# A change to a kernel

A Trainium2 kernel in raw Bass. Each change is traced through the code before it is run; then its result is given, and at the end why.

## The inputs

From the reference program:

~~~python
D_MODEL = 1024
BATCH = 1
SEQ = 2048
DEPTH = 1
DEC_BATCH = 1
DEC_SEQ = 256
PAST_LEN = 128
D_MIX = D_MODEL
D_HYENA = D_MIX // 2
HYENA_GROUPS = 8
HYENA_ORDER = 2
SHORT_CONV = 3
FILTER_BANDS = 16
FILTER_EMB = 1 + 2 * FILTER_BANDS
FILTER_HIDDEN = 64
N_DIR = 2
DECAY_MIN = -math.log(1e-2) / 1.5
DECAY_MAX = -math.log(1e-2) / 0.3
DECAY_SHIFT = 0.05
N_HEADS = 8
QK_NOPE = 64
QK_ROPE = 32
QK_HEAD = QK_NOPE + QK_ROPE
V_HEAD = 64
D_ATTN = N_HEADS * V_HEAD
Q_LORA = 256
KV_LORA = 128
ROPE_THETA = 10000.0
Q_BLOCK = 128
N_EXPERTS = 16
EC_CAPACITY = 2
D_EXPERT = 512
EPS = 1e-6
COL_HYENA = (HYENA_ORDER + 1) * D_HYENA
COL_Q = COL_HYENA + Q_LORA
COL_KV = COL_Q + KV_LORA
D_IN = COL_KV + QK_ROPE
kernel_name = "hymba_hyena_mla_ec_encoder"
~~~

The reference program's inputs, by name, type and shape:

~~~text
x_prompt: float32 [1, 2048, 1024]
x_sample: float32 [1, 256, 1024]
attn_norm: float32 [1, 1024]
w_in: float32 [1, 1024, 1952]
conv_w: float32 [1, 3, 1536]
conv_b: float32 [1, 1536]
filt_w1: float32 [1, 33, 64]
filt_b1: float32 [1, 64]
filt_w2: float32 [1, 64, 64]
filt_b2: float32 [1, 64]
filt_w3: float32 [1, 64, 2048]
filt_freq: float32 [1, 64]
filt_decay: float32 [1, 2, 2, 512]
hyena_bias: float32 [1, 2, 512]
q_a_norm: float32 [1, 256]
w_uq: float32 [1, 256, 768]
kv_a_norm: float32 [1, 128]
w_ukv: float32 [1, 128, 1024]
q_norm: float32 [1, 96]
k_norm: float32 [1, 96]
out_norm: float32 [1, 1024]
w_out: float32 [1, 1024, 1024]
mlp_norm: float32 [1, 1024]
w_router: float32 [1, 1024, 16]
w_gate: float32 [1, 16, 1024, 512]
w_up: float32 [1, 16, 1024, 512]
w_down: float32 [1, 16, 512, 1024]
~~~

## The kernel

This version passes the check below. Parts that the changes do not touch are left out, as marked.

~~~python
import math
from contextlib import ExitStack
import numpy as np
import concourse.bass as bass
from concourse import mybir
F32, F16, BF16 = mybir.dt.float32, mybir.dt.float16, mybir.dt.bfloat16
I32, U32 = mybir.dt.int32, mybir.dt.uint32
ALU = mybir.AluOpType
ACT = mybir.ActivationFunctionType
AX = mybir.AxisListType
P = 128
D = 1024
# ... lines 13 to 15 left out
NT = T // P
# ... lines 17 to 21 left out
NH, ND, QH, VH = 8, 64, 96, 64
# ... lines 23 to 26 left out
CAPS = tuple(2 * n // E_N for n in GROUPS)
def dft_tables(L):
# ... lines 29 to 32 left out
    k1 = np.where(q == 1, N1 // 2, q // 2)
    imag = (q > 1) & (q % 2 == 1)
    t1 = np.arange(T1)
    ang = 2 * np.pi * np.outer(t1, k1) / N1
# ... lines 37 to 39 left out
    last = np.zeros((2, J // 2, N1, J, T1))
# ... lines 41 to 95 left out
def in_pairs(eng, n, step):
    step(0, 0)
    step(1, 1)
    if n > 2:
        with eng.Fori(1, n // 2) as i:
# ... lines 101 to 123 left out
def copy_rows(eng, tile, ap, i, sem, store=False):
# ... lines 125 to 127 left out
    for m in range(n):
        part, whole = (tile, here) if g else (tile[m * P // n:(m + 1) * P // n, :], here[m])
        eng.dma_start(*((whole, part) if store else (part, whole))).then_inc(sem, 16)
# ... lines 131 to 133 left out
def project(nc, io):
# ... lines 135 to 138 left out
    NB = len(BLOCKS)
# ... lines 140 to 144 left out
    with ExitStack() as ctx:
# ... lines 146 to 169 left out
        def view(region, at, shape):
# ... lines 171 to 175 left out
            return flat.rearrange(f"p ({' '.join(names)}) -> p {' '.join(names)}",
# ... lines 177 to 218 left out
        block = ctx.enter_context(nc.Block())
        def x_rows(t):
            return io["x_sample"][0] if t >= NTP else io["x_prompt"][0]
        def load_chunk(eng, n):
            eng.dma_start(wch[n % 2][:, :, :], io["w_in"][0, :, n * P:(n + 1) * P].rearrange("(k p) f -> p k f", p=P)
                          ).then_inc(wch_in[n % 2], 16)
        @block.sync
        def _(sp):
# ... lines 227 to 233 left out
            for half in range(2):
                f, h = slice(half * FEAT, (half + 1) * FEAT), slice(half * FH, (half + 1) * FH)
# ... lines 236 to 260 left out
            for n in range(NCH + 2):
# ... lines 262 to 264 left out
                if n >= 2:
                    sp.wait_ge(z_moved, NB * (n - 2) + 5)
                    sp.dma_start(io["Z"][NTP:, :, (n - 2) * P:(n - 1) * P].rearrange("i p c -> p i c"), zst[:, NTP:, :]
                                 ).then_inc(z_out[1], 16)
                if 1 <= n <= NCH:
                    sp.wait_ge(z_moved, NB * (n - 1) + 4)
                    sp.dma_start(io["Z"][0:NTP, :, (n - 1) * P:n * P].rearrange("i p c -> p i c"), zst[:, 0:NTP, :]
# ... lines 272 to 277 left out
        def _(pool):
# ... lines 279 to 293 left out
            def root_heads(m):
                for g in range(2):
                    heads = slice(NH * g, NH * g + NH)
# ... lines 297 to 310 left out
        def _(act):
# ... lines 312 to 361 left out
            def move_z(q):
# ... lines 363 to 366 left out
                tiles = slice(4 * at, min(4 * at + 4, NT))
# ... lines 368 to 406 left out
            for n in range(SLOTS + 6):
# ... lines 408 to 417 left out
                elif n % 3 == 1 and m < NT:
                    move_q(m)
                elif n % 3 == 2:
# ... lines 421 to 429 left out
        def _(pe):
# ... lines 431 to 515 left out
            for n in range(SLOTS + 6):
# ... lines 517 to 526 left out
                elif n % 3 == 1 and m < NT:
                    make_q(m)
                elif n % 3 == 2:
# ... lines 530 to 534 left out
        def _(dve):
# ... lines 536 to 559 left out
            def fold(n):
                at = F_STEPS * n + len(FCH) + 2
                for m, part in enumerate(TWO_PI):
                    dve.wait_ge(f_chain, at + m)
                    dve.scalar_tensor_tensor(arg, turns, -part, arg, ALU.mult, ALU.add).then_inc(f_chain, 1)
# ... lines 565 to 571 left out
            def size_gains():
# ... lines 573 to 579 left out
                dve.reciprocal(size[:, 0, :], size_in[:, :]).then_inc(sized, 1)
# ... lines 581 to 615 left out
                                      ).then_inc(conv, 1)
                    for m in (1, 2):
                        dve.wait_ge(conv, 6 * ch + 3 * g + m)
                        dve.scalar_tensor_tensor(out, u[:, m * T1[g]:m * T1[g] + n], taps[:, m, ch:ch + 1], out,
                                                 ALU.mult, ALU.add).then_inc(conv, 1)
            def norm_c(m):
                dve.wait_ge(have_rc, 1 + 2 * m // NT)
                if m >= 2:
                    dve.wait_ge(c_turned, m - 1)
                dve.tensor_scalar(cn[:, m % 2, 0:QL], c[:, m, 0:QL], rc[:, m, 0:1], None, ALU.mult)
                dve.tensor_scalar(cn[:, m % 2, QL:], c[:, m, QL:QL + KVL], rc[:, m, 1:2], None, ALU.mult).then_inc(c_normed, 1)
            def share_rope(m):
                if m == 0:
                    dve.wait_ge(u_done, 1)
                if m >= 2:
                    dve.wait_ge(heads_turned, 4 * m - 4)
                dve.tensor_copy(qk[m % 2][:, NH:, ND:], c[:, m, QL + KVL:].unsqueeze(1).to_broadcast([P, NH, RD])
                                ).then_inc(rope_moved, 1)
            def add_squares(m):
                dve.wait_ge(heads_sq, m + 1)
                if m:
                    dve.wait_ge(with_eps2, 2 * m)
                for g in range(2):
                    heads = slice(NH * g, NH * g + NH)
                    dve.tensor_reduce(ss[:, heads], sq[:, heads, :], AX.X, ALU.add).then_inc(summed, 1)
            def norm_heads(m):
                xh = qk[m % 2]
                turn = xh[:, :, ND:]
                half = RD // 2
                for g in range(2):
                    part = xh[:, NH * g:NH * g + NH, :]
                    dve.wait_ge(have_rh, 2 * m + g + 1)
                    dve.tensor_tensor(part, part, rh[:, NH * g:NH * g + NH].unsqueeze(2).to_broadcast([P, NH, QH]), ALU.mult
                                      ).then_inc(chain, 1)
                    dve.wait_ge(chain, 7 * m + 2 * g + 1)
                    dve.tensor_tensor(part, part, gain[:, g, :].unsqueeze(1).to_broadcast([P, NH, QH]), ALU.mult
                                      ).then_inc(chain, 1)
                dve.wait_ge(chain, 7 * m + 4)
                cos, nsin, sin = (rope[:, m, n0:n1].unsqueeze(1).to_broadcast([P, H2, n1 - n0])
                                  for n0, n1 in ((0, RD), (RD, RD + half), (RD + half, 2 * RD)))
                dve.tensor_tensor(ra, turn, cos, ALU.mult).then_inc(chain, 1)
                dve.tensor_tensor(rb[:, :, 0:half], turn[:, :, half:], nsin, ALU.mult).then_inc(chain, 1)
                dve.tensor_tensor(rb[:, :, half:], turn[:, :, 0:half], sin, ALU.mult).then_inc(chain, 1)
                dve.wait_ge(chain, 7 * m + 7)
                dve.tensor_tensor(turn, ra, rb, ALU.add).then_inc(roped, 1)
            dve.wait_ge(scaled, 5)
            norm_c(0)
            for n in range(SLOTS + 1):
                m = n // 3
                if n % 3 == 0 and 1 <= m < NT + 1:
                    add_squares(m - 1)
                if n and n % NB == 0:
                    convolve(n // NB - 1)
                if n % 3 == 1:
                    if m < NT:
                        share_rope(m)
                    if 1 <= m < NT + 1:
                        norm_heads(m - 1)
                if n % 3 == 2 and m + 1 < NT:
                    norm_c(m + 1)
MAX_UNIT = 32.0
def mixers(nc, io):
    with nc.sbuf_tensor("z", [P, NT, CH], F32) as z:
        attend(nc, io, z)
        clear_semaphores(nc)
        hyena(nc, io, z)
def attend(nc, io, z):
    L, LS = GROUPS
    QB = 512
    NQ, KT, QT = L // QB, L // P, L // P
    NS = NQ * KT
    LAG = 3
    AHEAD = 2
    LEAD = KT + 8
    CW = 512
    NC = L // CW
    TQ = QB // P
    VC = 1 + 3 * VH
    VC2 = 1 + 2 * VH
    SPLITS, V_SPLITS = 4 * NC, 8
# ... lines 696 to 708 stand in the diff
        def ps(name, shape):
            return ctx.enter_context(nc.psum_tensor("at_" + name, shape, F32))
        sem = semaphores(nc, ctx, "at_")
        eye = sb("eye", [P, P])
        q, k, v = sb("q", [QH, L]), sb("k", [QH, L]), sb("v", [P, KT, VH])
        q1 = [sb(f"q1{b}", [QH + 1, L], F16) for b in range(2)]
        k1 = [sb(f"k1{b}", [QH + 1, L], F16) for b in range(2)]
        q2 = [sb(f"q2{b}", [QH, L], F16) for b in range(2)]
        k2 = [sb(f"k2{b}", [QH, L], F16) for b in range(2)]
        vv = [sb(f"vv{b}", [P, KT, VC], BF16) for b in range(2)]
        zero = sb("zero", [P, 1])
        scale = sb("scale", [P, 1])
        vr = sb("vr", [P, KT, VH])
        mxs = sb("mxs", [P, TQ, NC])
        mx = sb("mx", [P, TQ])
        nmx = sb("nmx", [TQ, P], F16)
        pf = sb("pf", [P, 4, QB])
        p1 = [sb(f"p1{r}", [P, QB], F16) for r in range(4)]
        p2 = [sb(f"p2{r}", [P, QB], F16) for r in range(4)]
        rec = sb("rec", [P, 2, TQ])
        osum = sb("osum", [P, 2, TQ, VH])
        o = sb("o", [P, 2, QT, VH])
        pM = [ps(f"pM{r}", [P, 512]) for r in range(2)]
        pS = [ps(f"pS{r}", [P, 512]) for r in range(2)]
        pO = [ps(f"pO{r}", [P, 2, 512]) for r in range(2)]
        consts, ready = sem("consts"), sem("ready")
        qk_in, v_in, split, v_split = sem("qk_in"), sem("v_in"), sem("split"), sem("v_split")
        slot_made, max_ready, max_turned, max_moved, max_in = (
            sem("slot_made"), sem("max_ready"), sem("max_turned"), sem("max_moved"), sem("max_in"))
        p_free, pS_free, o_free, pM_free = sem("p_free"), sem("pS_free"), sem("o_free"), sem("pM_free")
        s_made, own_done, others_done = sem("s_made"), sem("own_done"), sem("others_done")
        inverted = sem("inverted")
        o_stored = [sem(f"o_stored{b}") for b in range(2)]
        z_in = sem("z_in")
        block = ctx.enter_context(nc.Block())
        def first(h):
# ... lines 745 to 758 stand in the diff
                return h, b, qb, at
            if not short(h + 1):
                return h + 1, 1 - b, qb - NQ, at
            block, at = divmod(n + LEAD - NS, len(short_slots_in))
            return (NH, 0, block, at) if block < NQ else None
        def slots_of(h, at):
            return short_slots_in[at] if short(h) else slots_in[at]
        def last_in(h):
            return len(short_slots_in) - 1 if short(h) else KT - 1
        def slots_before(h, qb):
            return NS * h + (2 if short(h) else KT) * qb
        def rest(eng, h, n):
            r = n % 4
            eng.wait_ge(p_free, NS * h + n + 1)
            eng.wait_ge(pS_free, NS * h + n + 3)
            eng.tensor_tensor(p2[r][:, :], pf[:, r, :], p1[r][:, :], ALU.subtract).then_inc(
                own_done if n in own else others_done, 1)
        def rest_ahead(eng, mine, h, n):
            steps = NSS if short(h) else NS
            if n + AHEAD < steps:
                if n + AHEAD in mine:
                    rest(eng, h, n + AHEAD)
            elif not short(h) and n + AHEAD - NS in mine:
                rest(eng, h + 1, n + AHEAD - NS)
        @block.sync
        def _(sp):
            def load(h):
                sp.dma_start(k[:, :], io["QK"][h + NH, :, 0:L]).then_inc(qk_in, 16)
                sp.dma_start(q[:, :], io["QK"][h, :, 0:L]).then_inc(qk_in, 16)
                sp.dma_start(v[:, :, :], io["V"][0:L, h, :].rearrange("(k p) d -> p k d", p=P)).then_inc(v_in, 16)
            def load_short():
                for x, heads in ((k, slice(NH, 2 * NH)), (q, slice(0, NH))):
                    sp.dma_start(x[:, :].rearrange("d (h t) -> d h t", h=NH), io["QK"][heads, :, L:].rearrange("h d t -> d h t")
                                 ).then_inc(qk_in, 16)
                sp.dma_start(v[:, :, :].rearrange("p (k h) d -> p k h d", k=KS),
                             io["V"][L:, :, :].rearrange("(k p) h d -> p k h d", p=P)).then_inc(v_in, 16)
            def load_when_split(h):
                sp.wait_ge(split, SPLITS * h)
                sp.wait_ge(v_split, V_SPLITS * h)
                load_short() if short(h) else load(h)
            def put_max(h, b, qb):
                sp.wait_ge(max_moved, NQ * h + qb + 1)
                sp.dma_start(q1[b][QH:QH + 1, qb * QB:(qb + 1) * QB], nmx[:, :]).then_inc(max_in, 16)
            def store(h, b):
                sp.wait_ge(o_free, NQ * h + NQ + 2)
                sp.dma_start(io["YA"][0:L, h * VH:(h + 1) * VH].rearrange("(k p) d -> p k d", p=P), o[:, b, :, :]
                             ).then_inc(o_stored[b], 16)
            def store_short():
                sp.wait_ge(o_free, NQ * NH + NQ + 2)
                sp.dma_start(io["YA"][L:, :].rearrange("(k p) c -> p k c", p=P),
                             o[:, 0, :, :].rearrange("p (k h) d -> p k (h d)", k=KS)).then_inc(o_stored[0], 16)
            load(0)
            sp.dma_start(eye[:, :], io["tab_eye"]).then_inc(consts, 16)
            sp.dma_start(scale[:, :], io["S"]).then_inc(consts, 16)
            load_when_split(1)
            put_max(0, 0, 0)
            for h in range(NH):
# ... lines 816 to 826 stand in the diff
            store(NH - 1, 1)
# ... lines 828 to 833 stand in the diff
            pool.wait_ge(ready, 1)
            for b in range(2):
                pool.memset(k1[b][QH:QH + 1, :], MAX_UNIT).then_inc(ready, 1)
                pool.wait_ge(ready, 2 * b + 2)
                pool.memset(vv[b][:, :, 0:1], 1.0).then_inc(ready, 1)
                pool.wait_ge(ready, 2 * b + 3)
            def split_v(h, b, m):
                step, half = divmod(m, 2)
                tiles = slice(half * KT // 2, (half + 1) * KT // 2)
                parts = vv[b][:, tiles, 1:].rearrange("p k (s d) -> p s k d", s=3)
                pool.wait_ge(v_split, V_SPLITS * h + m - 1) if m >= 2 else pool.wait_ge(v_in, 16 * h + 16)
                nil = zero[:, :].unsqueeze(2).to_broadcast([P, KT // 2, VH])
                if step == 0:
                    ins = pool.tensor_tensor(parts[:, 0, :, :], v[:, tiles, :], nil, ALU.add)
                elif step == 1:
                    ins = pool.tensor_tensor(vr[:, tiles, :], v[:, tiles, :], parts[:, 0, :, :], ALU.subtract)
                elif step == 2:
                    ins = pool.tensor_tensor(parts[:, 1, :, :], vr[:, tiles, :], nil, ALU.add)
                else:
                    ins = pool.tensor_tensor(parts[:, 2, :, :], vr[:, tiles, :], parts[:, 1, :, :], ALU.subtract)
                ins.then_inc(v_split, 1)
            def head(h, b):
                for n in range(NS):
                    rest_ahead(pool, others, h, n)
                    if n in v_split_at:
                        if n == v_split_at[0]:
                            pool.wait_ge(p_free, NS * h + 4)
                        split_v(h + 1, 1 - b, v_split_at.index(n))
# ... lines 862 to 886 stand in the diff
            pe.wait_ge(consts, 32)
# ... lines 888 to 894 stand in the diff
                if short(h):
                    at = (2 * qb + j) * LS
                    for t in range(KS):
                        last = pe.matmul(pM[j % 2][:, t * LS:(t + 1) * LS], q1[b][0:QH, at + t * P:at + (t + 1) * P],
                                         k1[b][0:QH, at:at + LS], start=True, stop=True)
                    last.then_inc(slot_made, 1)
                    return
                tile, at = qb * TQ + j // NC, (j % NC) * CW
                pe.matmul(pM[j % 2][:, :], q1[b][0:QH, tile * P:(tile + 1) * P], k1[b][0:QH, at:at + CW],
                          start=True, stop=True).then_inc(slot_made, 1)
            def lead(h, b, qb, at):
                for j in slots_of(h, at):
                    slot(h, b, qb, j)
                if at == last_in(h):
                    pe.wait_ge(max_ready, NQ * h + qb + 1)
# ... lines 910 to 917 stand in the diff
                pairs = [(slice(kt * P, (kt + 1) * P), slice(qb * QB, (qb + 1) * QB), slice(0, QB))]
                if short(h):
                    pairs = [(slice(x * LS + kt * P, x * LS + (kt + 1) * P), slice(x * LS, (x + 1) * LS),
                              slice(x % 2 * LS, (x % 2 + 1) * LS)) for x in (2 * qb, 2 * qb + 1)]
                for keys, queries, cols in pairs:
                    out = pS[n % 2][:, cols]
                    pe.matmul(out, k1[b][:, keys], q1[b][:, queries], start=True, stop=False)
                    pe.matmul(out, k1[b][0:QH, keys], q2[b][:, queries], start=False, stop=False)
                    last = pe.matmul(out, k2[b][:, keys], q1[b][0:QH, queries], start=False, stop=True)
                last.then_inc(s_made, 1)
            def values(h, b, n):
                r = n % 4
                tiles = KS if short(h) else KT
                qb, kt = divmod(n, tiles)
                if n in own:
                    pe.wait_ge(own_done, len(own) * h + own.index(n) + 1)
                else:
                    pe.wait_ge(others_done, len(others) * h + others.index(n) + 1)
                if n == 0:
                    pe.wait_ge(v_split, V_SPLITS * h + V_SPLITS)
                if kt == 0:
                    pe.wait_ge(o_free, NQ * h + qb + 1)
                for t in range(TQ):
                    of_v = kt * NH + 2 * qb + t // KS if short(h) else kt
                    for part, cols in ((p1, VC), (p2, VC2)):
                        last = pe.matmul(pO[qb % 2][:, t // 2, (t % 2) * VC:(t % 2) * VC + cols],
                                         part[r][:, t * P:(t + 1) * P], vv[b][:, of_v, 0:cols],
                                         start=(kt == 0 and t % 2 == 0 and part is p1), stop=(kt == tiles - 1),
                                         skip_group_check=True)
                last.then_inc(p_free, 1)
            def head(h, b):
                for n in range(NS):
                    if n + LAG < NS:
                        scores(h, b, n + LAG)
                    else:
                        scores(h + 1, 1 - b, n + LAG - NS)
                    values(h, b, n)
                    ahead = leading(h, b, n)
                    if ahead:
                        lead(*ahead)
            for n in range(-LEAD, 0):
# ... lines 959 to 965 stand in the diff
                values(NH, 0, n)
        @block.vector
        def _(dve):
# ... lines 969 to 982 stand in the diff
                dve.wait_ge(slot_made, J + 1)
                if j == 0 and not (first(h) and qb == 0):
                    dve.wait_ge(max_ready, NQ * h + qb)
                if short(h):
                    dve.tensor_reduce(mxs[:, KS * j:KS * j + KS, 0], pM[j % 2][:, :].rearrange("p (t k) -> p t k", t=KS), AX.X,
                                      ALU.max).then_inc(pM_free, 1)
                    return
                dve.tensor_reduce(mxs[:, j // NC, j % NC:j % NC + 1], pM[j % 2][:, :], AX.X, ALU.max).then_inc(pM_free, 1)
            def join(h, qb):
                block = NQ * h + qb
                dve.wait_ge(pM_free, slots_before(h, qb + 1) + 2)
                if not (first(h) and qb == 0):
                    dve.wait_ge(max_turned, block)
                if short(h):
# ... lines 997 to 1002 stand in the diff
                dve.tensor_scalar(nmx[:, :], pM[0][0:TQ, 0:P], -1.0 / MAX_UNIT, None, ALU.mult).then_inc(max_moved, 1)
# ... lines 1004 to 1022 stand in the diff
                if short(h):
                    out = o[:, b, :, :].rearrange("p (k h) d -> p h k d", k=KS)[:, 2 * qb:2 * qb + 2]
                    sums, recs = (x.rearrange("p (h k) d -> p h k d", k=KS) for x in (sums, recs))
                dve.tensor_tensor(out, sums, recs, ALU.mult).then_inc(o_free, 1)
            def head(h, b):
                for n in range(NS):
                    rest_ahead(dve, own, h, n)
# ... lines 1030 to 1050 stand in the diff
                    normalise(NH - 1, 1, NQ - 1)
                elif n >= KS and n % KS:
                    normalise(NH, 0, n // KS - 1)
            normalise(NH, 0, NQ - 1)
def hyena(nc, io, z):
    with ExitStack() as ctx:
        def sb(name, shape, dt=F32):
            return ctx.enter_context(nc.sbuf_tensor(f"hy_{name}", shape, dt))
        s = {"norm": sb("norm", [P, 2, 2, DH]),
             "hidden": sb("hidden", [2 * FH, T]),
             "z": z,
             "first": sb("first", [P, 2, 2, P]), "last": sb("last", [P, 2, 2, P]), "ones": sb("ones", [P, P])}
        for order in range(2):
            first_stage(nc, io, s, order)
            spectrum_products(nc, io, s, order)
            if order == 0:
                last_stage(nc, io, s)
        clear_semaphores(nc)
        merge(nc, io, s)
def group_of(i):
    return 1 if i >= NTP else 0
def stage_rows(x, g):
    N1, r0 = 2 * GROUPS[g] // N2, 2 * sum(GROUPS[:g])
    return x[r0:r0 + N2 * N1, :].rearrange("(t b r) c -> b t r c", b=N1 // 2, r=2)
def first_stage(nc, io, s, order):
    LAG = 2
    RING = LAG + 1
    with ExitStack() as ctx:
        def sb(name, shape):
            return ctx.enter_context(nc.sbuf_tensor(f"fs{order}_{name}", shape, F32))
        def ps(name):
            return ctx.enter_context(nc.psum_tensor(f"fs{order}_{name}", [P, 2, DH], F32))
        sem = semaphores(nc, ctx, f"fs{order}_")
        w3 = sb("w3", [2 * FH, DH])
        decay = sb("decay", [P, 2, DH])
        negt = sb("negt", [P, NT])
        win = sb("win", [P, 2, 2, DH])
        tap = sb("tap", [P, RING, 2, DH])
        sd = sb("sd", [P, RING, 2, DH])
        size = sb("size", [P, 2, DH])
        a = sb("a", [P, 2, 2, 3, DH])
        pH, pZ = ps("pH"), ps("pZ")
        pA = [ps(f"pA{m}") for m in range(2)]
        wts, zeroed, windows = sem("wts"), sem("zeroed"), sem("windows")
        h_made, tapped, sized, summed, mixed = sem("h_made"), sem("tapped"), sem("sized"), sem("summed"), sem("mixed")
        a_made, a_moved = sem("a_made"), sem("a_moved")
        hidden_in, cleared, z_made, z_moved = sem("hidden_in"), sem("cleared"), sem("z_made"), sem("z_moved")
        a_out = [sem(f"a_out{b}") for b in range(2)]
        block = ctx.enter_context(nc.Block())
        def in_steps(step, lag):
            for i in range(NT + LAG):
                if i < NT:
                    step(i)
                if i >= LAG:
                    lag(i - LAG)
        @block.sync
        def _(sp):
            if order == 0:
                for d in range(2):
                    sp.dma_start(s["hidden"][d * FH:(d + 1) * FH, :], io["H"]).then_inc(hidden_in, 16)
            for d in range(2):
                at = (2 * d + order) * DH
                sp.dma_start(w3[d * FH:(d + 1) * FH, :], io["filt_w3"][0, :, at:at + DH]).then_inc(wts, 16)
                sp.dma_start(decay[:, d, :], io["filt_decay"][0, d, order:order + 1, :].to_broadcast([P, DH])).then_inc(wts, 16)
            for g, at in enumerate((0, NTP)):
                sp.dma_start(negt[:, at:at + GROUPS[g] // P], io[f"tab_negt{g}"]).then_inc(wts, 16)
            if order == 0:
                for g in range(2):
                    sp.dma_start(s["first"][:, g, :, :], io[f"tab_first{g}"]).then_inc(hidden_in, 16)
                for g in range(2):
                    sp.dma_start(s["last"][:, g, :, :], io[f"tab_last{g}"]).then_inc(hidden_in, 16)
            for i in range(NT):
                b = i % 2
                sp.wait_ge(a_moved, 2 * i + 2)
                sp.wait_ge(z_moved, i + 1)
                for h in range(2):
                    sp.dma_start(io["F"][i * 2 * P + h * P:i * 2 * P + (h + 1) * P, :], a[:, b, h, :, :]).then_inc(a_out[b], 16)
            for b in range(2):
                sp.wait_ge(a_out[b], 16 * NT)
        @block.gpsimd
# ... lines 1131 to 1157 left out
        def _(pe):
# ... lines 1159 to 1162 left out
            def step(i):
                if i:
                    pe.wait_ge(tapped, i)
                for d in range(2):
                    side = slice(d * FH, (d + 1) * FH)
                    last = pe.matmul(pH[:, d, :], s["hidden"][side, rows(i)], w3[side, :], start=True, stop=True)
                last.then_inc(h_made, 1)
            def both_halves(out, i, x):
                for h in range(2):
                    half = slice(h * P // 2, (h + 1) * P // 2)
# ... lines 1173 to 1185 left out
        def _(dve):
# ... lines 1187 to 1203 left out
            def lag(i):
                b, sums = i % 2, s["norm"][:, group_of(i), :, :]
# ... lines 1206 to 1208 left out
                dve.tensor_tensor(sums, sums, size[:, :, :], ALU.add).then_inc(summed, 1)
# ... lines 1210 to 1215 left out
def spectrum_products(nc, io, s, order):
    NB = [L // N2 for L in GROUPS]
# ... lines 1218 to 1220 left out
    with ExitStack() as ctx:
# ... lines 1222 to 1237 left out
        g_made, g_moved, total, inverted = sem("g_made"), sem("g_moved"), sem("total"), sem("inverted")
        g_out = [sem(f"g_out{b}") for b in range(2)]
        src, dst = ([stage_rows(io[x], g) for g in range(2)] for x in ("F", "G"))
        block = ctx.enter_context(nc.Block())
# ... lines 1242 to 1253 left out
        def _(sp):
            for n in range(STEPS):
                r = n % 4
                g, m = place(n)
                k1 = {0: NB[g], 1: 0}.get(m, m - 1)
                if n >= 4:
                    sp.wait_ge(g_made, n - 3)
                sp.dma_start(tab[r][:, :, :], io[f"tab_spec{g}"][k1]).then_inc(step_in[r], 16)
# ... lines 1262 to 1314 left out
        def _(dve):
# ... lines 1316 to 1324 left out
            def lag(n):
                if n in (4, 6):
                    g = n // 2 - 2
                    dve.wait_ge(total, 2)
                    dve.reciprocal(s["norm"][:, g, 0, :], pN[g][:, :]).then_inc(inverted, 1)
# ... lines 1330 to 1337 left out
            dve.wait_ge(inverted, 2)
def last_stage(nc, io, s):
    order = 0
    with ExitStack() as ctx:
# ... lines 1342 to 1351 left out
        block = ctx.enter_context(nc.Block())
# ... lines 1353 to 1363 left out
        def _(pe):
            for i in range(NT):
# ... lines 1366 to 1369 left out
                for h in range(2):
                    half = slice(h * P // 2, (h + 1) * P // 2)
# ... lines 1372 to 1393 left out
def merge(nc, io, s):
    ORDER = 1
    with ExitStack() as ctx:
# ... lines 1397 to 1419 left out
        x2 = sb("x2", [P, 2, D])
# ... lines 1421 to 1428 left out
        inverted, chain, bias_in, biased = sem("inverted"), sem("chain"), sem("bias_in"), sem("biased")
# ... lines 1430 to 1438 left out
        block = ctx.enter_context(nc.Block())
# ... lines 1440 to 1446 left out
        def _(sp):
# ... lines 1448 to 1469 left out
            for t in range(NT):
                if t + 3 < NT:
                    sp.wait_ge(inverted, t + 1)
# ... lines 1473 to 1477 left out
                copy_rows(sp, x2[:, t % 2, :], of_group(t, ("y_prompt", "y_sample")), t, x2_out[t % 2], store=True)
# ... lines 1479 to 1518 left out
        def _(act):
# ... lines 1520 to 1551 left out
            def square_x(t):
# ... lines 1553 to 1559 left out
                act.activation(junk[:, :], x2[:, b, :], ACT.Square, scale=D ** -0.5, accum_out=mx[:, b:b + 1]).then_inc(x_squared, 1)
# ... lines 1561 to 1580 left out
        def _(pe):
            def invert(t):
# ... lines 1583 to 1585 left out
                for h in range(2):
                    half = slice(h * P // 2, (h + 1) * P // 2)
                    last = pe.matmul(pV[half, :], last_dft[:, int(t >= NTP), h, half], gin[:, t % 3, h, :], start=True, stop=True)
                last.then_inc(inverted, 1)
# ... lines 1590 to 1637 left out
        def _(dve):
            def close(t):
                b = t % 2
                out = y[:, b, 0:DH]
                dve.wait_ge(inverted, t + 1)
# ... lines 1643 to 1659 left out
            def add(t):
# ... lines 1661 to 1665 left out
                for h in range(2):
                    dve.tensor_tensor(x2[:, b, h * 512:(h + 1) * 512], x[:, b, h * 512:(h + 1) * 512],
                                      pU[:, h * 512:(h + 1) * 512], ALU.add).then_inc(added, 1)
            def norm_x(t):
# ... lines 1670 to 1674 left out
                dve.scalar_tensor_tensor(xn[:, b, :], x2[:, b, :], rx[:, b:b + 1], mgain[:, :], ALU.mult, ALU.mult
# ... lines 1676 to 1706 left out
def load_gate_up(eng, io, weights, e, b):
    for name in ("gate", "up"):
        eng.dma_start(weights[name][b][:, :, :], io["w_" + name][0, e, :, :].rearrange("(k p) f -> p k f", p=P)
                      ).then_inc(weights["gu_in"][b], 16)
def load_down(eng, io, weights, e, b):
    eng.dma_start(weights["down"][b][:, :, :], io["w_down"][0, e, :, :].rearrange("(k p) f -> p k f", p=P)
                  ).then_inc(weights["d_in"][b], 16)
def choose(nc, io, chosen, weights):
    assert CAPS[0] == 2 * P
    NC, NJ = len(SLOT_TILES), NT // 2
    HALF = tuple(n // 2 for n in GROUPS)
    tile_pairs = [(j, j + NTP // 2) for j in range(NTP // 2)] + [(NTP, NTP + 1)]
    assert len(tile_pairs) == NJ
    with ExitStack() as ctx:
# ... lines 1721 to 1741 left out
        block = ctx.enter_context(nc.Block())
# ... lines 1743 to 1777 left out
        def _(dve):
# ... lines 1779 to 1787 left out
            step(dve.reciprocal(inv[:, :, :], tot[:, :, :]), chain, 4)
            step(dve.tensor_tensor(ex[:, :, :, :], ex[:, :, :, :], over_experts(inv[:, :, :]), ALU.mult), chain, 5)
            count = 0
            for g, order in ((1, 1), (0, 2)):
                dve.wait_ge(aff_ready, order)
                rest = aff[:, sum(HALF[:g]):sum(HALF[:g + 1])]
                s0 = sum(CAPS[:g])
                for r in range(CAPS[g] // 8):
                    eight = slice(s0 + 8 * r, s0 + 8 * r + 8)
                    v8, i8 = lists[:, 1, eight], idx[:, eight]
                    step(dve.max(v8, rest), eights, count + 1)
                    step(dve.max_index(i8, v8, rest), eights, count + 2)
                    step(dve.match_replace(rest, v8, rest, -1.0), eights, count + 3)
                    count += 3
            step(dve.tensor_copy(lists[:, 0, 0:NTOK], idx[:, :]), listed, 1)
            of_sample = slice(CAPS[0], NTOK)
# ... lines 1804 to 1825 left out
            for j in range(PARTS):
                group = slice(j * CAPS[1], (j + 1) * CAPS[1])
                step(dve.tensor_scalar(chosen["gather"][group, 2, :], token[group, 2, :], float(PARTS),
                                       float(PARTS * GROUPS[0] + j), ALU.mult, ALU.add), merged, NC + 9 + j)
def experts(nc, io, chosen, weights):
    NC = len(SLOT_TILES)
# ... lines 1832 to 1834 left out
    with ExitStack() as ctx:
# ... lines 1836 to 1855 left out
        part = sb("part", [CAPS[1], D])
# ... lines 1857 to 1863 left out
        block = ctx.enter_context(nc.Block())
        def over_experts(eng, step):
            step(0, 0, True)
            step(1, 1, True)
            with eng.Fori(1, E_N // 2 - 1) as i:
# ... lines 1869 to 1873 left out
        def _(sp):
# ... lines 1875 to 1880 left out
            with sp.Fori(0, E_N // 2 - 1) as i:
# ... lines 1882 to 1983 left out
        def _(dve):
# ... lines 1985 to 1994 left out
            def step(e, b, more):
# ... lines 1996 to 2005 left out
                for c, (_, _, n) in enumerate(SLOT_TILES):
                    if c == 0:
                        dve.wait_ge(placed, 3 * e + 3)
                    for h in range(2):
                        half = slice(h * 512, (h + 1) * 512)
                        dve.wait_ge(y_made, 2 * NC * e + 2 * c + h + 1)
                        if c == 2:
                            dve.tensor_scalar(part[0:n, half], pY[n * h:n * h + n, half], now_w[b][0:n, c:c + 1], None, ALU.mult
                                              ).then_inc(halved, 1)
                            dve.wait_ge(halved, 2 * e + h + 1)
                            dve.scalar_tensor_tensor(ys[b][c][0:n, half], pY[n * (2 + h):n * (2 + h) + n, half],
                                                     now_w[b][0:n, c:c + 1], part[0:n, half], ALU.mult, ALU.add
                                                     ).then_inc(y_ready, 1)
                            continue
# ... lines 2020 to 2039 left out
SCRATCH = {
    "H": (FH, T),
    "Z": (NT, P, CH),
# ... lines 2043 to 2052 left out
def build(nc, io, phases=PHASES):
# ... lines 2054 to 2062 left out
    io = {name: nc.dram_tensor("in_" + name, laid_shape(name), F32, kind="ExternalInput").ap() for name in INPUTS}
    for name, a in tables().items():
        arrays[name] = a
        io[name] = nc.dram_tensor(name, a.shape, F32, kind="ExternalInput").ap()
    for name, shape in SCRATCH.items():
        io[name] = nc.dram_tensor("s_" + name, shape, F32, kind="Internal").ap()
    for name, L in (("y_prompt", GROUPS[0]), ("y_sample", GROUPS[1])):
        io[name] = nc.dram_tensor(name, (1, L, D), F32, kind="ExternalOutput").ap()
# ... lines 2071 to 2073 left out
~~~

## The check

Each version is built for the chip and then run in the instruction-level simulator with its race detector on. The run must end, and the outputs must be finite and agree with the reference within bounds. A version can fail by a data race, a semaphore race, a deadlock, NaN or inf, wrong values, a read of memory that it has not written, or a refusal by the build. The simulator fills memory that was never written with NaN and refuses most reads of bytes that still belong to an earlier tile.

## Change 1, to the kernel above

~~~diff
--- before.py
+++ after.py
@@ -696,13 +696,19 @@
     KS = LS // P
     NSS = NH // 2 * KS
     assert NH * LS == L and 2 * LS == QB and KS * 2 == TQ
-    slots_in = [(0, 1)] + [(j,) for j in range(2, KT)] + [()]
+    slots_in = [(0, 1)] + [(j,) for j in range(2, 9)] + [(9, 10)] + [(j,) for j in range(11, KT)] + [(), ()]
     short_slots_in = [(0,), (1,), (), ()]
-    split_at = [3 + 2 * j for j in range(SPLITS)]
-    v_split_at = [5 + 4 * m for m in range(V_SPLITS)]
+    pieces = ([("k", 0, c) for c in range(NC)] + [("q", 0, 0), ("q", 1, 0)] + [("k", 1, c) for c in range(NC)]
+              + [("q", part, c) for c in range(1, NC) for part in range(2)])
+    assert len(pieces) == SPLITS and len(slots_in) == KT
+    def pieces_until(*last):
+        return max(pieces.index(piece) for piece in last) + 1
+    split_at = [2 + 13 * j // 4 for j in range(SPLITS)]
+    v_split_at = [5 + 7 * m for m in range(V_SPLITS)]
     norm_at = 3
-    own = [n for n in range(NS) if n % 3 == 0]
-    others = [n for n in range(NS) if n % 3]
+    own = [n for n in range(NS) if n % KT in (9, 12, 15)]
+    others = [n for n in range(NS) if n not in own]
+    z_in_heads = [range(i * NT // 3, (i + 1) * NT // 3) for i in range(3)]
     with ExitStack() as ctx:
         def sb(name, shape, dt=F32):
             return ctx.enter_context(nc.sbuf_tensor("at_" + name, shape, dt))
@@ -745,14 +751,6 @@
             return isinstance(h, int) and h == 0
         def short(h):
             return isinstance(h, int) and h == NH
-        def over_heads(eng, head):
-            head(0, 0)
-            head(1, 1)
-            with eng.Fori(1, NH // 2 - 1) as i:
-                head(2 * i, 0)
-                head(2 * i + 1, 1)
-            head(NH - 2, 0)
-            head(NH - 1, 1)
         def leading(h, b, n):
             qb, at = divmod(n + LEAD, KT)
             if qb < NQ:
@@ -816,11 +814,13 @@
                 b = h % 2
                 if h:
                     store(h - 1, 1 - b)
-                put_max(h, b, 1)
-                put_max(h, b, 2)
+                for qb in range(1, NQ):
+                    put_max(h, b, qb)
+                    if h == 0:
+                        for i in z_in_heads[qb - 1]:
+                            sp.dma_start(z[:, i, :], io["Z"][i]).then_inc(z_in, 16)
                 if h < NH - 1:
                     load_when_split(h + 2)
-                put_max(h, b, 3)
                 put_max(h + 1, 1 - b, 0)
             for block in range(1, NQ):
                 put_max(NH, 0, block)
@@ -828,6 +828,7 @@
             store_short()
             sp.wait_ge(o_stored[0], 16 * (NH // 2 + 1))
             sp.wait_ge(o_stored[1], 16 * NH // 2)
+            sp.wait_ge(z_in, 16 * NT)
         @block.gpsimd
         def _(pool):
             pool.memset(zero[:, :], 0.0).then_inc(ready, 1)
@@ -862,25 +863,23 @@
             for m in range(V_SPLITS):
                 split_v(0, 0, m)
             rest(pool, 0, 1)
-            over_heads(pool, head)
+            for h in range(NH):
+                head(h, h % 2)
             for n in range(NSS):
                 rest_ahead(pool, others, NH, n)
         @block.scalar
         def _(act):
             act.sem_inc(pS_free, 2)
             act.wait_ge(consts, 32)
-            act.wait_ge(qk_in, 32)
-            for i in range(NT):
-                act.dma_start(z[:, i, :], io["Z"][i]).then_inc(z_in, 16)
             def head(h, b):
                 for n in range(NSS if short(h) else NS):
                     act.wait_ge(s_made, NS * h + n + 1)
                     act.wait_ge(p_free, NS * h + n + 1)
                     act.activation(pf[:, n % 4, :], pS[n % 2][:, 0:QB], ACT.Exp, scale=scale[:, 0:1])
                     act.activation(p1[n % 4][:, :], pS[n % 2][:, 0:QB], ACT.Exp, scale=scale[:, 0:1]).then_inc(pS_free, 1)
-            over_heads(act, head)
+            for h in range(NH):
+                head(h, h % 2)
             head(NH, 0)
-            act.wait_ge(z_in, 16 * NT)
         @block.tensor
         def _(pe):
             pe.sem_inc(p_free, 4)
@@ -888,7 +887,7 @@
             pe.wait_ge(ready, 5)
             def slot(h, b, qb, j):
                 if j == 0:
-                    pe.wait_ge(split, SPLITS * h + NC + qb + 1)
+                    pe.wait_ge(split, SPLITS * h + (SPLITS if short(h) else pieces_until(("k", 0, NC - 1), ("q", 0, qb))))
                     if not (first(h) and qb == 0):
                         pe.wait_ge(max_moved, NQ * h + qb)
                 pe.wait_ge(pM_free, slots_before(h, qb) + j + 1)
@@ -910,8 +909,11 @@
                     pe.transpose(pM[0][0:TQ, 0:P], mx[:, :], eye[:, :]).then_inc(max_turned, 1)
             def scores(h, b, n):
                 qb, kt = divmod(n, KS if short(h) else KT)
-                if n == 0:
-                    pe.wait_ge(split, SPLITS * h + SPLITS)
+                if short(h):
+                    if n == 0:
+                        pe.wait_ge(split, SPLITS * h + SPLITS)
+                elif kt * P % CW == 0:
+                    pe.wait_ge(split, SPLITS * h + pieces_until(("k", 1, kt * P // CW), ("q", 1, qb)))
                 if kt == 0:
                     pe.wait_ge(max_in, 16 * NQ * h + 16 * qb + 16)
                 pe.wait_ge(pS_free, NS * h + n + 1)
@@ -959,7 +961,8 @@
                 lead(*leading(0, 0, n))
             for n in range(LAG):
                 scores(0, 0, n)
-            over_heads(pe, head)
+            for h in range(NH):
+                head(h, h % 2)
             for n in range(NSS):
                 if n + LAG < NSS:
                     scores(NH, 0, n + LAG)
@@ -969,14 +972,15 @@
             dve.sem_inc(pM_free, 2)
             dve.sem_inc(o_free, 2)
             def split_qk(h, b, j):
-                x, x1, x2 = ((k, k1[b], k2[b]), (q, q1[b], q2[b]))[j // NC % 2]
-                c = slice(j % NC * CW, (j % NC + 1) * CW)
+                of, part, column = pieces[j]
+                x, x1, x2 = {"k": (k, k1[b], k2[b]), "q": (q, q1[b], q2[b])}[of]
+                c = slice(column * CW, (column + 1) * CW)
                 if j == 0:
                     dve.wait_ge(qk_in, 32 * h + 32)
-                if j < 2 * NC:
+                if part == 0:
                     dve.tensor_copy(x1[0:QH, c], x[:, c]).then_inc(split, 1)
                 else:
-                    dve.wait_ge(split, SPLITS * h + j - 2 * NC + 1)
+                    dve.wait_ge(split, SPLITS * h + pieces.index((of, 0, column)) + 1)
                     dve.tensor_tensor(x2[:, c], x[:, c], x1[0:QH, c], ALU.subtract).then_inc(split, 1)
             def slot(h, qb, j):
                 J = slots_before(h, qb) + j
@@ -997,6 +1001,8 @@
                     dve.tensor_copy(mx[:, :], mxs[:, :, 0]).then_inc(max_ready, 1)
                 else:
                     dve.tensor_reduce(mx[:, :], mxs[:, :, :], AX.X, ALU.max).then_inc(max_ready, 1)
+            def move(h, qb):
+                block = NQ * h + qb
                 dve.wait_ge(max_turned, block + 1)
                 if not (first(h) and qb == 0):
                     dve.wait_ge(max_in, 16 * block)
@@ -1004,19 +1010,26 @@
             def lead(h, b, qb, at):
                 for j in slots_of(h, at):
                     slot(h, qb, j)
+                if at == last_in(h) - 1:
+                    join(h, qb)
                 if at == last_in(h):
-                    join(h, qb)
-            def normalise(h, b, qb):
+                    move(h, qb)
+            def normalise(h, b, qb, parts=(0, 1, 2)):
                 o_at = qb % 2
                 dve.wait_ge(p_free, NS * h + (KS if short(h) else KT) * (qb + 1) + 4)
                 if qb == 0 and not early(h):
                     dve.wait_ge(o_stored[b], 8 * h - 8 * b)
                 sums = pO[o_at][:, :, 0:2 * VC].rearrange("p a (t d) -> p a t d", d=VC)
-                dve.reciprocal(rec[:, o_at, :].rearrange("p (a t) -> p a t", a=2), sums[:, :, :, 0]).then_inc(inverted, 1)
+                if 0 in parts:
+                    dve.reciprocal(rec[:, o_at, :].rearrange("p (a t) -> p a t", a=2), sums[:, :, :, 0]).then_inc(inverted, 1)
                 for a in range(2):
+                    if a not in parts:
+                        continue
                     dve.tensor_reduce(osum[:, o_at, a * 2:(a + 1) * 2, :],
                                       sums[:, a, :, 1:].rearrange("p t (s d) -> p t d s", s=3), AX.X, ALU.add
                                       ).then_inc(inverted, 1)
+                if 2 not in parts:
+                    return
                 dve.wait_ge(inverted, 3 * (NQ * h + qb + 1))
                 out, sums, recs = o[:, b, qb * TQ:(qb + 1) * TQ, :], osum[:, o_at, :, :], rec[:, o_at, :].unsqueeze(2)
                 recs = recs.to_broadcast([P, TQ, VH])
@@ -1030,21 +1043,24 @@
                     ahead = leading(h, b, n)
                     if ahead:
                         lead(*ahead)
-                    if n % KT == norm_at:
+                    if n % KT in range(norm_at, norm_at + 3):
+                        part = (n % KT - norm_at,)
                         if n >= KT:
-                            normalise(h, b, n // KT - 1)
+                            normalise(h, b, n // KT - 1, part)
                         elif not first(h):
-                            normalise(h - 1, 1 - b, NQ - 1)
+                            normalise(h - 1, 1 - b, NQ - 1, part)
                     if n in split_at:
                         split_qk(h + 1, 1 - b, split_at.index(n))
-            for j in range(NC + 1):
+            needed = pieces_until(("k", 0, NC - 1), ("q", 0, 0))
+            for j in range(needed):
                 split_qk(0, 0, j)
             for n in range(-LEAD, 0):
                 lead(*leading(0, 0, n))
-                if n + LEAD + NC + 1 < SPLITS:
-                    split_qk(0, 0, n + LEAD + NC + 1)
+                if needed <= n + LEAD + needed < SPLITS:
+                    split_qk(0, 0, n + LEAD + needed)
             rest(dve, 0, 0)
-            over_heads(dve, head)
+            for h in range(NH):
+                head(h, h % 2)
             for n in range(NSS):
                 rest_ahead(dve, own, NH, n)
                 if n == 0:
~~~

### Trace

1. Inventory, in diff order.
- Constants: `slots_in`, `pieces`, `split_at`, `v_split_at`, `own`, `others` and `z_in_heads` change.
- `over_heads` becomes Python `for h in range(NH)` loops on four engines.
- sync: three `put_max` calls come before the load; z DMAs move here from the scalar queue, on `z_in`.
- gpsimd: a new loop only; `rest(pool, 0, 1)` stays.
- scalar: the z DMAs and the `qk_in` and `z_in` waits go.
- tensor: the `split` thresholds in `slot` and `scores` change.
- vector: `split_qk` follows `pieces`; `join` splits into `join` and `move`; `normalise` is cut in three; the prologue changes; `rest(dve, 0, 0)` stays.

2. Sizes. L=2048 and LS=256 give NQ=4, KT=16, NS=64, NC=4, KS=2, NSS=8, LEAD=24. `slots_in` has 1+7+1+5+2 = 16 entries, equal to KT, and covers slots 0..15. `pieces` has 4+2+4+6 = 16, equal to SPLITS. Both asserts hold. `split_at` is 2,5,8,11,15,18,21,24,28,31,34,37,41,44,47,50. `v_split_at` is 5,12,...,54.

3. Piece order. k part 0 has indices 0..3, q(0,0) is 4, q(1,0) is 5, k part 1 is 6..9, and the q pairs for columns 1..3 are 10..15. A part-1 piece waits for its part-0 index + 1, which is always earlier on DVE. `scores` at n=0 waits for max(6,5)+1 = 7, covering k part 0, q(0,0), q(1,0) and k(1,0). At qb=1 it waits for 12, covering q(1,1). At kt=4 with qb=0 it waits for 8, covering k(1,1). These read thresholds cover their operands.

4. Prologue splits: `needed` is 5. The loop makes piece n+24+5 for n+24 = 0..10, which are pieces 5..15. PE's first slot waits for 5, and DVE makes those first. No cycle arises there.

5. `join` and `move`. `join` runs at at=14, after slot 15 at at=13. PE transposes at at=15 after `max_ready`; `move` waits for `max_turned` block+1. The next block's slot 0 on PE waits for `max_moved`, so pM[0] is protected. For the short head, `join` falls at at=2 and `move` at at=3, after both slots.

6. `normalise` parts. The three calls increment `inverted` 1+1+1 times, and part 2 waits for 3*(block+1), as before. Parts at n%16 = 3,4,5 all precede release of pO by `o_free`, issued in part 2. Counts match.

7. z loads. `z_in_heads` gives ranges 0..5, 6..11 and 12..17, used for qb-1 = 0..2 at h=0. That makes 18 DMAs, and sync ends with `sp.wait_ge(z_in, 16 * NT)`. Every row lands before the block closes.

8. Long-head overwrite. At DVE n=2 of head h, `split_qk` overwrites k1[1-b], last read by scores(h-1,63). DVE first runs lead for n+24=26, qb=1, at=10, slot 12, which waits for PE's `slot_made`. PE issued that matmul after those scores, and the Trainium skill's TensorE page says MATMULs complete in program order. The write is ordered.

9. `own`/`others`. `own` is now n%16 in (9,12,15), 12 entries; `others` has 52, beginning 0,1,2. Does the prologue still match? DVE runs `rest(dve, 0, 0)`. The increment is `own_done if n in own else others_done`. Formerly 0%3==0 chose `own_done`; now 0 is in `others`, so DVE increments `others_done`. gpsimd runs `rest(pool, 0, 1)`, which increments `others_done` too. From `rest_ahead` at n=0 onward gpsimd makes 2,3,4 and so on. At a head's end, n=62 and 63 give gpsimd the next head's 0 and 1. Head 0 totals 1+51 = 52, so the totals match while the first two increments come from different engines.

10. Does anything order those two? PE's values(0,0,0) waits `others_done >= 0+0+1 = 1` and reads p2[0]. DVE's rest waits for `p_free >= 1`, `pS_free >= 3`. gpsimd's waits for `p_free >= 2`, `pS_free >= 4`. The latter proves ACT finished exp of n=0 and n=1, and says nothing about DVE's subtraction. PE scores follow the prologue leads, but the last PE lead, slot J=24, needs only `pM_free >= 25`, meaning DVE has done 23 reductions (J 0..22). Its J=23, J=24 and `rest(dve,0,0)` may all be outstanding. gpsimd's preceding `split_v` work waits on `v_in` and its own `v_split`. No edge runs from DVE's rest to gpsimd's rest.

11. Consequence: the wait for 1 can be met by DVE's increment for p2[0] or by gpsimd's for p2[1]. In the latter case PE reads p2[0] unordered with its write. The wait for n=1 needs 2 and is sound, since both must have arrived. Only the first wait is ambiguous. DVE may well be faster in time, but that speed is no ordering.

12. Later head change, short head. In head 7, `leading` at n=40 gives divmod(0,4), so lead(8,0,0,0) and slot 0. PE waits for `split >= 16*8+16 = 144`. DVE has run split positions up to 37 in head 7, 12 pieces, so `split` is 140. The last four are at n=41,44,47,50.

13. Can DVE get past n=40? Its lead runs before its split and waits for `slot_made >= 512+1`. Eight heads made 8*64 = 512 slots, and the transposes increment `max_turned` instead. PE needs 144, DVE needs 513: a cycle. The old positions ended at 33, ahead of n=40. This is a certain deadlock if the run gets that far.

14. Weighing. Two faults stand. The deadlock is certain on every schedule but comes in head 7. The `others_done` fault sits at PE's very first `values` wait. The missing order between the two increments is structural, so a detector that checks ordering sees it whichever engine happens to be faster. It is met roughly eight heads earlier, so the forecast is a semaphore race on `others_done`, with the `split` deadlock as the failure if that race goes unflagged.

Verdict before the run: it fails with a semaphore race (chance of passing: 2 in 100).

### Result

The version failed with a semaphore race.

~~~text
SemaphoreRace: Pool (I-4424) increments semaphore 174:at_others_done from 1 to 2 and is not ordered after PE (I-7991)'s wait for it >= 1, which can be met by DVE (I-16187) (incremented it to 1) and also by this update: on hardware the wait may pass after either.
~~~

## Trying a fix

Steps 9 to 11 found it: DVE (I-16187) makes `at_others_done` 1, Pool (I-4424) makes it 2 unordered with PE's (I-7991) wait for 1. Pool must own both prologue rests. Steps 12 and 13 found the `split` deadlock; its threshold should name the pieces each short block reads.

~~~diff
--- before.py
+++ after.py
@@ -863,4 +863,5 @@
             for m in range(V_SPLITS):
                 split_v(0, 0, m)
+            rest(pool, 0, 0)
             rest(pool, 0, 1)
             for h in range(NH):
@@ -888,5 +889,5 @@
             def slot(h, b, qb, j):
                 if j == 0:
-                    pe.wait_ge(split, SPLITS * h + (SPLITS if short(h) else pieces_until(("k", 0, NC - 1), ("q", 0, qb))))
+                    pe.wait_ge(split, SPLITS * h + pieces_until(("k", 0, NC - 1), ("q", 0, qb)))
                     if not (first(h) and qb == 0):
                         pe.wait_ge(max_moved, NQ * h + qb)
@@ -1059,5 +1060,4 @@
                 if needed <= n + LEAD + needed < SPLITS:
                     split_qk(0, 0, n + LEAD + needed)
-            rest(dve, 0, 0)
             for h in range(NH):
                 head(h, h % 2)
~~~

Pool alone now increments `others_done`, in the order 0, 1, 2, with 52 per head. Short blocks wait for 5, 11, 13 and 15 pieces at n=40, 44, 48 and 52, when DVE has made 12, 13, 15 and 16; each reads only column `qb`. The counts and buffer orders close, no space is added, and a fault behind an unprinted line is the remaining risk. Chance of passing: 88 in 100.

The patched version passed the check.

The run confirms that the patched version completes without the race or a deadlock; it was not run on a chip. It cures both faults, though neither hunk was tested alone: the need for the `split` hunk rests on the count in steps 12 and 13, and no run shows it. The price is that DVE no longer makes prologue index 0 beside Pool. Each short threshold still covers all four `k` part 0 pieces, more than its block reads, without closing a cycle.

## Why change 1 failed

The rule behind the message, for increments of 1 as here: an increment that a wait for at least a count does not count must be ordered after that wait, or after the increments that the wait counts. Pool's increment was ordered after neither. Before the change, `n % 3 == 0` kept one engine per semaphore and so protected the same prologue calls.

A chip could be harmed: the Trainium skill's architecture overview describes engines as parallel, ordered only by semaphores, and the message says the hardware wait may pass after either. PE could then read `p2[0]` before it is written (not run).

The trace in hindsight. The forecast before the first run was right. Steps 9 and 10 decided it, and the result confirms their missing edge. Step 11 is false where it says "The wait for n=1 needs 2 and is sound, since both must have arrived. Only the first wait is ambiguous". Pool's n=2 needs `p_free` >= 3 (it starts at 4) and `pS_free` >= 5 (2 plus three exponentials), neither dependent on DVE's subtraction, so Pool's n=1 and n=2 alone can give 2. `p2[1]` is still written by then, but `p2[0]` need not be. Step 6 is false where it says "The three calls increment `inverted` 1+1+1 times": part 0 runs the reciprocal and the reduction for `a` = 0, part 1 the reduction for `a` = 1, and part 2 neither, so the counts are 2, 1 and 0. The total of 3 for which part 2 waits is right. The deadlock in steps 12 and 13 recounts correctly, but no run reached it. In the patched version the first short slot needs 128+5 = 133, and `split` stands at 140 there.

To carry over. When work indices are reassigned between engines that signal through separate semaphores, recheck hand-written prologue calls as well as the loops: each call must either run on the engine that makes the other increments of its index's semaphore, or have its increment ordered against theirs and the waits as the rule asks.
